# A change to a kernel

A Trainium2 kernel in Tile. Each change is traced through the code before it is run; then its result is given, and at the end why.

## The inputs

From the reference program:

~~~python
D_MODEL = 1024
BATCH = 1
SEQ = 256
DEPTH = 1
MIX_WIDTH = D_MODEL
POOL_WIDTH = MIX_WIDTH // 2
POOL_WINDOWS = (2, 4, 8, 16)
N_POOL_GROUPS = len(POOL_WINDOWS)
POOL_GROUP_DIM = POOL_WIDTH // N_POOL_GROUPS
ATTN_WIDTH = MIX_WIDTH - POOL_WIDTH
HEAD_DIM = 64
N_ATTN_HEADS = ATTN_WIDTH // HEAD_DIM
DILATED_BRANCHES = ((128, 1), (512, 4), (2048, 16))
ATTN_BLOCK = 128
IN_WIDTH = POOL_WIDTH + 3 * ATTN_WIDTH
N_REL_BUCKETS = 32
REL_MAX_EXACT = N_REL_BUCKETS // 2
REL_MAX_DISTANCE = 2048
N_EXPERTS = 32
TOP_K = 4
D_EXPERT = D_MODEL
SWIGLU_LIMIT = 7.0
SWIGLU_ALPHA = 1.702
MOE_BLOCK = 128
PLE_DIM = 256
NORM_EPS = 1e-6
NEG_INF = -1e30
DEPTH_2 = 2
EPS = 1e-6
ROPE_THETA = 10000.0
NEG_INF_2 = -1e30
D_FF = 2816
N_BRANCH = 3
MIX_WIDTH_2 = 512
MLA_HEADS = 8
MLA_Q_RANK = 256
MLA_KV_RANK = 128
MLA_NOPE = 64
MLA_ROPE = 32
MLA_V = 64
MLA_QK = MLA_NOPE + MLA_ROPE
ATTN_BLOCK_Q = 128
GDN_HEADS = 4
GDN_DK = 128
GDN_DV = 128
GDN_CONV = 4
GDN_CHUNK = 64
MOBA_HEADS = 8
def setup_inputs(seed=0):
    out = dict(first_inputs(seed))
    for name, value in second_inputs(seed + 1).items():
        if name != "x":
            out[name + "_2"] = value
    return out
def setup_inputs(seed=0):
    import zlib
    import numpy as np
    out = dict(_drawn_inputs(seed))
    spreads = {}
    factors = {'b_gate_up': 8.0,
     'b_down': 8.0,
     'g_ple': 5.631,
     'ffa_norm_2': 4.241,
     'mix_norm_2': 3.331,
     'mla_cq_norm_2': 8.0,
     'mla_ckv_norm_2': 8.0,
     'mla_q_norm_2': 8.0,
     'mla_k_norm_2': 8.0,
     'gdn_out_norm_2': 7.176,
     'moba_q_norm_2': 8.0,
     'moba_k_norm_2': 8.0,
     'ffb_norm_2': 5.158}
    for name, (base, spread) in spreads.items():
        noise = np.random.default_rng([zlib.crc32(name.encode()), seed]).standard_normal(out[name].shape)
        drawn = base * np.exp(spread * noise) if base else spread * noise
        out[name] = jnp.asarray(drawn.astype(out[name].dtype))
    for name, factor in factors.items():
        out[name] = (out[name] * factor).astype(out[name].dtype)
    return out
~~~

## The kernel

This version passes the check below. Parts that the changes do not touch are left out, as marked.

~~~python
import math
from contextlib import ExitStack, contextmanager
import numpy as np
import concourse.bass as bass
import concourse.tile as tile
from concourse import mybir
F32 = mybir.dt.float32
F32R = mybir.dt.float32r
BF = mybir.dt.bfloat16
I32 = mybir.dt.int32
U32 = mybir.dt.uint32
U8 = mybir.dt.uint8
AF = mybir.ActivationFunctionType
OP = mybir.AluOpType
AX = mybir.AxisListType
PSUM = bass.MemoryType.PSUM
DRAM = bass.MemoryType.DRAM
P = 128
S = 256
D = 1024
KD = D // P
E = 32
CAP = 64
T4 = 12
EPS = 1e-6
BIG = 1e30
DFF = 2816
SLOTS = 16
WARM = 14
BANKS = {"mm": 4, "at": 2, "gd": 2}
LEVELS = (1, 2, 4, 8, 16, 32, 64)
def consts():
    i = np.arange(P)
    r, c = i[:, None], i[None, :]
    parts = {
        "ident": np.eye(P),
        "upper": r <= c,
        "before": r < c,
        "ones": np.ones((P, P)),
        "mask_t": np.where(c < r, -BIG, 0.0),
        "causal": np.where(c > r, -BIG, 0.0),
        "iota64": np.broadcast_to(np.arange(CAP), (P, CAP)),
        "iota32": np.broadcast_to(np.arange(E), (P, E)),
    }
    for name, half in (("mla", 16), ("moba", 32)):
        pos = np.arange(S, dtype=np.float32)
        freq = np.float32(10000.0) ** (-np.arange(half, dtype=np.float32) * np.float32(2.0) / np.float32(2 * half))
        ang = pos[:, None] * freq[None, :].astype(np.float32)
        for fn, t in (("cos", np.cos(ang)), ("sin", np.sin(ang))):
# ... lines 50 to 52 left out
    off, at = {}, 0
# ... lines 54 to 58 left out
    t = np.arange(S)
    for g, w in enumerate((2, 4, 8, 16)):
        cnt = np.minimum(t + 1, w).astype(np.float32)
        m = (t[:, None] <= t[None, :]) & (t[:, None] > t[None, :] - w)
# ... lines 63 to 79 left out
CONST, OFF = consts()
GAINS = [("g_mix", "g_mix", 0, KD), ("pool_scale", "pool_scale", 0, 4), ("g_ffn", "g_ffn", 0, KD), ("g_ple", "g_ple", 0, KD),
         ("g_final", "g_final", None, KD)]
for _l in range(2):
    GAINS += [((n, _l), n + "_2", _l, w) for n, w in (("ffa_norm", KD), ("mix_norm", KD), ("ffb_norm", KD), ("mla_cq_norm", 2),
                                                     ("mla_ckv_norm", 1), ("gdn_out_norm", 1))]
GAINS += [("conv", "gdn_conv_2", None, 96)]
def layout(a):
    gains = np.concatenate([(a[n] if l is None else a[n][l]).reshape(-1, P) for _, n, l, _ in GAINS]).T
    turned = lambda v: v.T.reshape(-1, P, S).transpose(1, 0, 2).reshape(P, -1)
    bgu = a["b_gate_up"][0].reshape(E, 4, 512).transpose(1, 0, 2).reshape(4 * E, 512)
    out = {"l_gains": gains, "l_x": turned(a["x"][0]), "l_p": turned(a["p"][0, 0]), "l_bgu": bgu}
    return {k: np.ascontiguousarray(v) for k, v in out.items()}
class Net:
    def __init__(self, tc, a):
        self.tc, self.nc, self.a = tc, tc.nc, a
    def setup(self, ctx):
        nc, a = self.nc, self.a
        self.dram = ctx.enter_context(self.tc.tile_pool(name="dram", bufs=1, space=DRAM))
        self.keep = ctx.enter_context(self.tc.tile_pool(name="keep", bufs=1))
        self.x2 = self.keep.tile([P, 2, D], F32, name="x2")
        self.ps = ctx.enter_context(self.tc.tile_pool(name="ps", bufs=1, space=PSUM))
        self.ring = ctx.enter_context(self.tc.tile_pool(name="ring", bufs=3))
        k = self.keep
        self.zero = k.tile([P, 512], BF, name="zero")
        nc.gpsimd.memset(self.zero, 0.0)
        self.ready(AF.Exp)
        b = self.bank("gd")
        for _ in range(WARM):
            nc.tensor.matmul(b, self.zero[:, :P], self.zero, start=True, stop=True)
        self.cm = k.tile([P, CONST["c_main"].shape[1]], F32, name="cm")
        self.c = {n: self.cm[:, o:o + w] for n, (o, w) in OFF.items()}
        self.ident = self.c["ident"]
        cols = k.tile([P, sum(g[-1] for g in GAINS)], F32, name="cols")
        nc.scalar.dma_start(cols, a["l_gains"])
        nc.scalar.dma_start(self.cm[:, :P], a["c_main"][:, :P])
        self.cols, at = {}, 0
        for key, _, _, n in GAINS:
# ... lines 118 to 120 left out
    def ready(self, f):
        t = self.keep.tile([P, 1], F32, name="ready", tag="ready", bufs=2)
        self.nc.scalar.activation(t, self.zero[:, :1], f)
    def slot(self, dt=F32):
        return self.big.tile([P, 2048], dt, name="slot", tag="slot")
    def bank(self, kind="at"):
        return self.ps.tile([P, 512], F32, name="bank_" + kind, tag=kind, bufs=BANKS[kind])
    def gain(self, name):
        return lambda b: self.cols[name][:, b:b + 1]
    def consts2(self):
        nc, k = self.nc, self.keep
        self.cols["first_ffa"] = k.tile([P, KD], F32, name="first_ffa")
        nc.vector.tensor_mul(self.cols["first_ffa"], self.cols["g_final"], self.cols["ffa_norm", 0])
        for n, c in (("identb", "ident"), ("causb", "causal"), ("maskb", "mask_t")):
            t = k.tile([P, P], BF, name=n)
            nc.vector.tensor_copy(t, self.c[c])
            setattr(self, n, t)
    def rsqrt(self, pool, v, n, name):
        nc = self.nc
        s = pool.tile([P, n], I32, name=name + "_s", tag=f"rs_s{n}", bufs=2)
        nc.vector.tensor_scalar(s, v.bitcast(I32), 1, None, op0=OP.logical_shift_right)
        y = pool.tile([P, n], F32, name=name + "_y", tag=f"rs_y{n}", bufs=4)
        nc.vector.tensor_scalar(y.bitcast(I32), s, -1.0, float(0x5F3759DF), op0=OP.mult, op1=OP.add)
        t = pool.tile([P, n], F32, name=name + "_t", tag=f"rs_t{n}", bufs=2)
        for _ in range(3):
# ... lines 146 to 150 left out
    def rstd(self, pool, x, name, keep=None):
        return self.rms(pool, self.squares(pool, x, name), name, keep)
    def squares(self, pool, x, name):
        nc = self.nc
        ss = pool.tile([P, 2], F32, name=name + "_ss", tag="ss", bufs=2)
        for t in range(2):
            junk = pool.tile([P, D], F32, name=name + "_j", tag="junk", bufs=1)
            nc.scalar.activation(junk, x[:, t, :], AF.Square, accum_out=ss[:, t:t + 1])
        return ss
    def rms(self, pool, ss, name, keep=None):
        nc = self.nc
        v = pool.tile([P, 2], F32, name=name + "_v", tag="ssv", bufs=2)
        nc.vector.tensor_scalar(v, ss, 1.0 / D, EPS, op0=OP.mult, op1=OP.add)
        return self.rsqrt(keep or pool, v, 2, name)
    def row_bcast(self, bank, cols, n):
        nc = self.nc
        nc.tensor.matmul(bank, cols.to_broadcast([P, P]), self.ident, start=True, stop=True)
    def chunk(self, src, kk, n, between=()):
        nc = self.nc
        src = src if isinstance(src, list) else [src]
        step = min(kk, max(1, 2048 // n))
        half = max(1, 1024 // n)
        out = []
        for k0 in range(0, kk, step):
            m = min(step, kk - k0)
            st = self.ring.tile([P, 2048], F32, name="st", tag="st")
            v = st[:, :m * n].rearrange("p (k f) -> p k f", f=n)
            at = 0
            for ap in src:
                w = half if between else m
                for k1 in range(0, m, w):
                    i = nc.sync.dma_start(v[:, k1:k1 + w, at:at + ap.shape[1]],
                                          ap[(k0 + k1) * P:(k0 + k1 + w) * P, :].rearrange("(k p) f -> p k f", p=P))
                    self.loads.append(i)
                    if between:
                        between.pop(0)()
                at += ap.shape[1]
            for k1 in range(0, m, half):
                hm = min(half, m - k1)
                if self.wsp is None:
                    wh = self.slot(F32R)
                    wh, wl = wh[:, :1024], wh[:, 1024:]
                else:
                    wh = self.wsp.tile([P, 1024], F32R, name="wh", tag="wh")
                    wl = self.wsp.tile([P, 1024], F32R, name="wl", tag="wl")
                wh = wh[:, :hm * n].rearrange("p (k f) -> p k f", f=n)
                wl = wl[:, :hm * n].rearrange("p (k f) -> p k f", f=n)
                nc.scalar.copy(wh, v[:, k1:k1 + hm, :])
                nc.vector.tensor_sub(wl, v[:, k1:k1 + hm, :], wh.bitcast(F32))
                out += [(wh[:, k, :], wl[:, k, :]) for k in range(hm)]
        return out
    def dense(self, outs, xh, xl, w, start=True, stop=True, k0=0, ts=(0, 1)):
        nc = self.nc
        n = len(w)
        for k, (wh, wl) in enumerate(w):
            for t in ts:
                out = outs[t]
                sl = slice(t * P, (t + 1) * P)
                a, b = xh[:, k0 + k, sl], xl[:, k0 + k, sl]
                nc.tensor.matmul(out, a, wh, start=start and k == 0, stop=False)
                nc.tensor.matmul(out, a, wl, start=False, stop=False)
                nc.tensor.matmul(out, b, wh, start=False, stop=stop and k == n - 1)
    def dense_t(self, outs, xh, xl, w):
        nc = self.nc
        n = len(w)
        for k, (wh, wl) in enumerate(w):
            for f, out in enumerate(outs):
                a, b = wh[:, f * P:(f + 1) * P], wl[:, f * P:(f + 1) * P]
                kw = dict(skip_group_check=True)
                nc.tensor.matmul(out, a, xh[:, k, :], start=k == 0 and f % 2 == 0, stop=False, **kw)
                nc.tensor.matmul(out, a, xl[:, k, :], start=False, stop=False, **kw)
                nc.tensor.matmul(out, b, xh[:, k, :], start=False, stop=k == n - 1, **kw)
    def banks(self, n, w=512):
        return [self.bank("mm")[:, :w] for _ in range(n)]
    def halves(self):
        b = self.banks(2)
        return [b[f // 2][:, f % 2 * S:(f % 2 + 1) * S] for f in range(4)]
    def turn(self, x, nb, xh, xl, gain=None, b0=0, kinds=("at", "gd")):
        nc = self.nc
        x = x if isinstance(x, list) else [x[:, t, :] for t in range(2)]
# ... lines 231 to 250 left out
    def behind(self, *ins):
        with ExitStack() as s:
            for i in ins:
                s.enter_context(self.tc.issue_after(i.ins))
            yield
    def attention(self, pool, heads, scores, vals, oh, ol, bias=None, scale=None, kinds=("at",)):
        nc = self.nc
        kw = dict(skip_group_check=True)
        for h0 in range(0, heads, 2):
            kind = kinds[h0 // 2 % len(kinds)]
            es, ts = [], []
            for h in (h0, h0 + 1):
# ... lines 263 to 269 left out
                e = pool.tile([P, 3 * P], F32, name="at_e", tag="at_e", bufs=3)
# ... lines 271 to 274 left out
                m = pool.tile([P, 2], F32, name="at_m", tag="at_m", bufs=4)
# ... lines 276 to 279 left out
                l = pool.tile([P, 2], F32, name="at_l", tag="at_l", bufs=4)
# ... lines 281 to 283 left out
                r = pool.tile([P, 2], F32, name="at_r", tag="at_r", bufs=4)
# ... lines 285 to 288 left out
            for e in es:
# ... lines 290 to 292 left out
                eT = pool.tile([P, 3 * P], F32, name="at_t", tag="at_t", bufs=2)
# ... lines 294 to 304 left out
    def mixer1(self, x):
        nc, a = self.nc, self.a
        self.wsp = None
        with self.tc.tile_pool(name="m1", bufs=1, reuse_waits="tile") as pool:
# ... lines 309 to 311 left out
            def tokens_in(k0):
                nc.sync.dma_start(xt[:, k0:k0 + 4, :], turned[:, k0:k0 + 4, :])
                for k in range(k0, k0 + 4):
                    g = self.gain("g_mix")(k)
                    nc.scalar.activation(xh[:, k, :], xt[:, k, :], AF.Copy, scale=g)
                    nc.vector.scalar_tensor_tensor(xl[:, k, :], xt[:, k, :], g, xh[:, k, :].bitcast(F32), op0=OP.mult,
                                                   op1=OP.subtract)
            def x_in():
                for t in range(2):
                    nc.sync.dma_start(x[:, t, :], a["x"][0][t * P:(t + 1) * P, :])
# ... lines 322 to 329 left out
            rrow = pool.tile([P, S], F32, name="rrow")
# ... lines 331 to 342 left out
            def tokens(i):
                w = self.chunk(w_in[:, i * 512:(i + 1) * 512], KD, 512)
                y = vu[:, i // 3]
                bks = self.banks(2)
                self.dense(bks, xh, xl, w)
                for t, bk in enumerate(bks):
                    nc.scalar.activation(y[:, t, :], bk, AF.Copy, scale=r[:, t:t + 1])
                return y
            v = tokens(3)
            with self.tc.issue_after(self.loads[-1].ins):
# ... lines 353 to 356 left out
                wr = self.first.tile([P, KD, E], F32, name="wr")
                nc.sync.dma_start(wr, a["w_router"][0].rearrange("(k p) e -> p k e", p=P))
                brt = self.first.tile([P, E], F32, name="brt")
                nc.sync.dma_start(brt, a["b_router"][0:1, :].to_broadcast([P, E]))
                nc.sync.dma_start(self.cm[:, P:], a["c_main"][:, P:])
                self.bgu = self.pre.tile([P, 512], F32, name="bgu")
                nc.sync.dma_start(self.bgu, a["l_bgu"])
                self.bdn = self.pre.tile([E, D], F32, name="bdn", tag="bdn")
                nc.sync.dma_start(self.bdn, a["b_down"][0])
                self.masks = self.keep.tile([P, 14, P // 2], U8, name="masks")
# ... lines 367 to 370 left out
            def scores(h):
                o = (h % 2) * 64
                return qT[o:o + 64, h // 2, :], kT[o:o + 64, h // 2, :]
# ... lines 374 to 377 left out
            for g in range(4):
# ... lines 379 to 382 left out
                pt = pool.tile([P, S], F32, name="pt", tag="pt", bufs=2)
# ... lines 384 to 392 left out
            ss = pool.tile([P, 4], F32, name="ss4")
            hT = by_token(self.slot())
            for c in range(2):
# ... lines 396 to 404 left out
                for t in range(2):
                    junk = pool.tile([P, D], F32, name="rj", tag="junk", bufs=1)
# ... lines 407 to 410 left out
            self.lg = self.first.tile([P, 2, E], F32, name="lg")
# ... lines 412 to 430 left out
    def distances(self, pool):
        nc, a = self.nc, self.a
        rb = pool.tile([33, 8], F32, name="rb")
        nc.vector.memset(rb[32:33, :], 1.0)
        nc.scalar.dma_start(rb[:32, :], a["rel_bias"])
        oh = pool.tile([33, 384], F32, name="oh")
# ... lines 437 to 439 left out
        br = pool.tile([8, 384], F32, name="br")
        nc.vector.tensor_copy(br, bb[:8, :384])
        row = self.dram.tile([8, P, 384], F32, name="bias_128")
# ... lines 443 to 451 left out
    def route(self, pool, x):
# ... lines 453 to 456 left out
        G = keep.tile([P, 2, E], F32, name="G")
        rank = keep.tile([P, 2, E], F32, name="rank")
        M = pool.tile([P, 2, E], F32, name="M")
        sm = lambda shape, name, dt=F32: pool.tile([P] + shape, dt, name=name)
        mx, ix, ixf = sm([2, 8], "mx"), sm([2, 8], "ix", U32), sm([2, 8], "ixf")
# ... lines 462 to 467 left out
        eq = pool.tile([P, 2, 4, E], F32, name="eq")
# ... lines 469 to 474 left out
        nc.tensor.matmul(bk[:, :E], c["before"], M[:, 0, :], start=True, stop=True, skip_group_check=True)
        nc.tensor.matmul(bk[:, E:2 * E], c["before"], M[:, 1, :], start=False, stop=False, skip_group_check=True)
        nc.tensor.matmul(bk[:, E:2 * E], c["ones"], M[:, 0, :], start=False, stop=True, skip_group_check=True)
        for t in range(2):
            nc.tensor.matmul(bk[:1, 2 * E:3 * E], c["ones"][:, :1], M[:, t, :], start=False, stop=t == 1, skip_group_check=True)
# ... lines 480 to 483 left out
        most, mf = keep.tile([1, 1], I32, name="most"), pool.tile([1, 1], F32, name="most_f")
# ... lines 485 to 489 left out
        over = keep.tile([P, 2, E], F32, name="over")
        nc.vector.scalar_tensor_tensor(flat(over), flat(rank), float(CAP), flat(G), op0=OP.is_ge, op1=OP.mult)
        return G, rank, over, most
    def places(self, e0, r, rank):
        oh = self.pre.tile([P, 2, 2, CAP], F32, name="oh", tag="oh", bufs=2)
        for t in range(2):
            for o in range(2):
                self.nc.vector.tensor_scalar(oh[:, t, o, :], self.c["iota64"], rank[:, t, e0 + o:e0 + o + 1], r[:, t:t + 1],
                                             op0=OP.is_equal, op1=OP.mult)
        return oh
    def moe(self, x):
        nc, tc, r = self.nc, self.tc, self.r2
        first = self.biases(0)
        with tc.tile_pool(name="rt", bufs=1, reuse_waits="tile") as pool:
# ... lines 504 to 509 left out
        with tc.tile_pool(name="moe", bufs=1, reuse_waits="tile") as pool:
# ... lines 511 to 521 left out
    def down_bias(self, pool, G):
# ... lines 523 to 526 left out
        GT = pool.tile([E, S], F32, name="GT", tag="gt", bufs=1)
# ... lines 528 to 534 left out
    def rest(self, x, r, over, most):
        nc, a, tc, x2 = self.nc, self.a, self.tc, self.x2
        n = nc.values_load(most[0:1, 0:1], min_val=0, max_val=S)
        with tc.tile_pool(name="rest", bufs=1, reuse_waits="tile") as pool, tc.If(n > CAP):
            for t in range(2):
                hT = pool.tile([P, KD, P], F32, name="hT", tag="hT")
# ... lines 541 to 547 left out
                at = pool.tile([P, 1], F32, name="at", tag="at")
                nc.vector.memset(at, 0.0)
                with tc.For_i(0, E, 1) as e:
                    one = bass.ds(e, 1)
                    sel = pool.tile([P, E], F32, name="sel", tag="sel")
                    nc.vector.scalar_tensor_tensor(sel, self.c["iota32"], at, over[:, t, :], op0=OP.is_equal, op1=OP.mult)
                    gc = pool.tile([P, 1], F32, name="gc", tag="gc")
                    nc.vector.tensor_reduce(gc, sel, axis=AX.X, op=OP.add)
                    nc.vector.tensor_scalar(at, at, 1.0, None, op0=OP.add)
                    aT = pool.tile([P, KD, P], F32, name="aT", tag="aT")
                    for c in range(2):
                        cols = [slice(i * D + c * 512, i * D + (c + 1) * 512) for i in range(2)]
                        bias = pool.tile([P, 2, 512], F32, name="bias", tag="bias")
# ... lines 561 to 563 left out
                        for k in range(KD):
                            w = pool.tile([P, 2, 512], F32, name="w", tag="w")
# ... lines 566 to 570 left out
                        s = pool.tile([P, 512], F32, name="s", tag="s")
# ... lines 572 to 583 left out
                    for k in range(KD):
                        w = pool.tile([P, 2, 512], F32, name="w", tag="w")
# ... lines 586 to 592 left out
    def share(self, new=False):
        ring = len(self.turns) >= SLOTS if new else self.turns.pop(0)
        self.turns.append(ring)
        return self.ring.tile([P, 2048], F32, name="st", tag="st") if ring else self.slot()
# ... lines 597 to 609 left out
    def prefetch(self, n):
        with self.tc.issue_after(self.loads[-1].ins):
            for _ in range(n):
                self.fetch()
    def next_w(self):
        if not self.ahead:
            self.fetch()
        return self.ahead.pop(0)
    def biases(self, e):
        nc, b = self.nc, self.banks(2)
        for q in range(4):
            ro = (q % 2) * CAP
            sel = self.ident[:, q * E + e:q * E + e + 1].to_broadcast([P, CAP])
            nc.tensor.matmul(b[q // 2][ro:ro + CAP], sel, self.bgu, start=True, stop=False, skip_group_check=True)
        return b
    def pair(self, pool, e0, x, oh, G, rank, first):
        nc, c, x2 = self.nc, self.c, self.x2
        xe = pool.tile([P, KD, 2, CAP], F32, name="xe", tag="xe", bufs=2)
# ... lines 628 to 640 left out
        go = pool.tile([P, 2, 3, CAP], F32, name="go", tag="go", bufs=2)
        ya, yb = self.bank("at"), self.bank("at")
        for o in range(2):
# ... lines 644 to 655 left out
            g = pool.tile([P, 512], F32, name="g", tag="g", bufs=1)
            nc.vector.tensor_scalar(g, gb, 7.0, None, op0=OP.min)
            u = pool.tile([P, 512], F32, name="u", tag="u", bufs=1)
            nc.vector.tensor_scalar(u, ub, 7.0, -7.0, op0=OP.min, op1=OP.max)
            sg = pool.tile([P, 512], F32, name="sg", tag="sg", bufs=1)
            nc.scalar.activation(sg, g, AF.Sigmoid, scale=1.702)
            nc.vector.tensor_mul(g, g, sg)
            nc.vector.scalar_tensor_tensor(u, u, 1.0, g, op0=OP.add, op1=OP.mult)
            tb = self.bank("gd")
            for b in range(4):
                nc.tensor.transpose(tb[:, b * P:(b + 1) * P], u[:, b * P:(b + 1) * P], self.ident)
            aT = pool.tile([P, 4, 2, CAP], F32, name="aT", tag="aT", bufs=1)
            nc.scalar.copy(aT.rearrange("p a b c -> p (a b c)"), tb)
            for k in range(0, KD, 2):
                w = self.next_w()
# ... lines 671 to 677 left out
        ys = [pool.tile([P, 512], F32, name="ys", tag=n, bufs=1) for n in ("g", "sg")]
        nc.scalar.copy(ys[0], ya)
        nc.vector.tensor_copy(ys[1], yb)
        tb = self.bank("gd")
        for h in range(2):
            for t in range(2):
                nc.tensor.transpose(tb[:, h * S + t * P:h * S + (t + 1) * P], go[:, t, h:h + 2, :], self.ident)
        gt = pool.tile([P, 2, S], F32, name="gt", tag="gt", bufs=1)
        nc.scalar.copy(gt.rearrange("p a b -> p (a b)"), tb)
        for h in range(2):
            for t in range(2):
# ... lines 689 to 692 left out
    def embedded(self):
        nc, a = self.nc, self.a
        pt = self.pre.tile([P, 2, S], F32, name="pt", tag="bdn")
# ... lines 696 to 700 left out
        for h in range(2):
            for t, bk in enumerate(self.banks(2)):
                for k in range(2):
                    nc.tensor.matmul(bk, pt[:, k, t * P:(t + 1) * P], w[:, k, h * 512:(h + 1) * 512], start=k == 0, stop=k == 1)
                nc.scalar.copy(pr[:, t, h * 512:(h + 1) * 512], bk)
        return pr
    def ple(self, pool, x, pr):
        nc, a = self.nc, self.a
        w_gate = a["w_ple_gate"][0]
        with self.tc.issue_after(self.loads[-1].ins):
            w = self.chunk(w_gate[:, :512], KD, 512)
        xh, xl = (self.slot(F32R).rearrange("p (k s) -> p k s", s=S) for _ in range(2))
        self.turn(x, KD, xh, xl, self.gain("g_ple"))
        ss = pool.tile([P, 2], F32, name="ss3", tag="ss")
        for t in range(2):
            junk = pool.tile([P, D], F32, name="xe", tag="xe", bufs=2)
            nc.scalar.activation(junk, x[:, t, :], AF.Square, accum_out=ss[:, t:t + 1])
        r = self.rms(pool, ss, "r3")
        for h in range(2):
            if h:
                w = self.chunk(w_gate[:, 512:], KD, 512)
            bks = self.banks(2)
            self.dense(bks, xh, xl, w)
            for t, (n, bk) in enumerate(zip(("u", "sg"), bks)):
                sg = pool.tile([P, 512], F32, name="sg", tag=n, bufs=1)
                nc.scalar.activation(sg, bk, AF.Sigmoid, scale=r[:, t:t + 1])
                nc.vector.tensor_mul(sg, sg, pr[:, t, h * 512:(h + 1) * 512])
                xs = x[:, t, h * 512:(h + 1) * 512]
                nc.vector.tensor_add(xs, xs, sg)
    def final_norm(self, pool, x):
        nc, small = self.nc, self.small
        gf = pool.tile([P, D], F32, name="gf")
        nc.gpsimd.dma_start(gf, self.a["g_final"][None, :].to_broadcast([P, D]))
        normed = pool.tile([P, 2, D], F32, name="normed")
        v = small.tile([P, 2, 2], F32, name="v4", tag="v4")
        for t in range(2):
            nc.vector.tensor_mul(normed[:, t, :], x[:, t, :], gf)
            for i, y in enumerate((x, normed)):
                junk = small.tile([P, D], F32, name="sq4", tag="junk", bufs=1)
                nc.scalar.activation(junk, y[:, t, :], AF.Square, accum_out=v[:, i, t:t + 1])
        nc.vector.tensor_scalar(v, v, 1.0 / D, None, op0=OP.mult)
        nc.vector.tensor_scalar(v[:, 0, :], v[:, 0, :], EPS, None, op0=OP.add)
        nc.vector.scalar_tensor_tensor(v[:, 1, :], v[:, 0, :], EPS, v[:, 1, :], op0=OP.mult, op1=OP.add)
        r = self.rsqrt(small, v.rearrange("p i t -> p (i t)"), 4, "r4")
        for t in range(2):
            nc.gpsimd.tensor_scalar(x[:, t, :], normed[:, t, :], r[:, t:t + 1], None, op0=OP.mult)
        return r[:, 2:]
    def ffn(self, x, l, name, final=False, out=None):
        nc, a, tc = self.nc, self.a, self.tc
        w_in, w_out = a[name + "_w_in_2"][l], a[name + "_w_out_2"][l]
        with tc.tile_pool(name="ff", bufs=1, reuse_waits="tile") as pool:
            xh = pool.tile([P, KD, S], F32R, name="xh")
            xl = pool.tile([P, KD, S], F32R, name="xl")
            turned = self.turn(x, KD, xh, xl, self.gain("first_ffa" if final else (name + "_norm", l)))
            nb = DFF // P
            uh = pool.tile([P, nb, S], F32R, name="uh")
            ul = pool.tile([P, nb, S], F32R, name="ul")
            for f0 in range(0, DFF, 512):
                n = min(512, DFF - f0)
                m = n // P
                s = pool.tile([P, 4, S], F32, name="sg", tag="sg", bufs=2)
                for half in range(2):
                    w = self.chunk(w_in[:, half * DFF + f0:half * DFF + f0 + n], KD, n)
                    bs = [b.rearrange("p (f s) -> p f s", s=S) for b in self.banks(m // 2)]
                    self.dense_t([bs[f // 2][:, f % 2, :] for f in range(m)], xh, xl, w)
                    if f0 == half == 0:
                        with self.behind(*turned):
                            r = self.final_norm(pool, x) if final else self.rstd(self.small, x, "rf")
                        rh = self.small.tile([P, 2], F32, name="rf_h", tag="rf_h")
# ... lines 770 to 773 left out
                        rrow = pool.tile([P, 1, S], F32, name="rrow")
                        row = nc.vector.tensor_copy(rrow[:, 0, :], rb[:, :S])
                    for f, b in zip(range(0, m, 2), bs):
                        v = s[:, f:f + 2, :]
                        if half == 0:
                            nc.vector.tensor_tensor(v, b, rrow.to_broadcast([P, 2, S]), OP.mult)
                            nc.scalar.activation(v, v, AF.Silu)
                        else:
# ... lines 782 to 785 left out
            for c in range(2):
                ob = self.banks(2)
                for k0 in range(0, nb, 8):
                    kk = min(8, nb - k0)
                    w = self.chunk(w_out[k0 * P:(k0 + kk) * P, c * 512:(c + 1) * 512], kk, 512)
                    self.dense(ob, uh, ul, w, start=k0 == 0, stop=k0 + kk == nb, k0=k0)
                for t in range(2):
                    xs = x[:, t, c * 512:(c + 1) * 512]
                    nc.vector.scalar_tensor_tensor(xs, ob[t], rh[:, t:t + 1], xs, op0=OP.mult, op1=OP.add)
                    if out is not None:
                        nc.sync.dma_start(out[t * P:(t + 1) * P, c * 512:(c + 1) * 512], xs)
        return row
    def block2(self, x, out):
        tc = self.tc
        with (tc.tile_pool(name="small", bufs=2, reuse_waits="tile") as self.small,
              tc.tile_pool(name="tab", bufs=1, reuse_waits="tile") as tab,
              tc.tile_pool(name="wsp", bufs=3, reuse_waits="tile") as self.wsp):
            for l in range(2):
                begun = self.ffn(x, l, "ffa", l == 0)
                m = Mixer(self, x, l)
                with self.behind(begun):
                    m.tables(tab)
                with tc.tile_pool(name="mx", bufs=1, reuse_waits="tile") as pool:
                    m.run(pool)
                self.ffn(x, l, "ffb", out=out if l else None)
class Mixer:
    def __init__(self, net, x, l):
        self.n, self.nc, self.a, self.c, self.x, self.l = net, net.nc, net.a, net.c, x, l
        self.w_in = net.a["w_in_2"][l]
    def t2(self, tag, shape=(512,), dt=F32):
        t = self.pool.tile([P, 512], dt, name=tag, tag=tag, bufs={"g": 18, "gate": 3}[tag])
        if len(shape) == 3:
            return t[:, :math.prod(shape)].rearrange("p (h j i) -> p h j i", h=shape[0], i=shape[2])
        if len(shape) == 2:
            return t[:, :shape[0] * shape[1]].rearrange("p (a b) -> p a b", b=shape[1])
        return t[:, :shape[0]]
    def t4(self, shape, dt=F32):
        t = self.pool.tile([P, 1024], dt, name="t4", tag="t4", bufs=T4)
        n = shape[0] * shape[1]
        return t[:, :n].rearrange("p (a b) -> p a b", b=shape[1])
    def junk(self, n):
        return self.n.small.tile([P, D], F32, name="jk", tag="junk", bufs=1)[:, :n]
    def sm(self, n, name, bufs=1):
        return self.pool.tile([P, n], F32, name=name, tag=name, bufs=bufs)
    def cols(self, c0, n):
        return self.w_in[:, c0:c0 + n]
    def tables(self, tab):
        net, nc, a, c, l = self.n, self.nc, self.a, self.c, self.l
        row = {}
        for n, d in (("mla_q_norm_2", 96), ("mla_k_norm_2", 96), ("moba_q_norm_2", 64), ("moba_k_norm_2", 64),
                     ("gdn_a_log_2", 4), ("gdn_dt_bias_2", 4)):
            row[n] = tab.tile([P, d], F32, name=n)
            nc.scalar.dma_start(row[n], a[n][l:l + 1, :].to_broadcast([P, d]))
        self.al, self.dt = row["gdn_a_log_2"], row["gdn_dt_bias_2"]
        self.rot = {}
        for kind, half, o in (("mla", 16, 64), ("moba", 32, 0)):
            for n in "qk":
                t = tab.tile([P, 4, 2, half], F32, name=f"rot_{kind}_{n}")
                g = row[f"{kind}_{n}_norm_2"]
                for i, (fn, k) in enumerate((("cos", 0), ("sin", 0), ("cos", 1), ("sin", 1))):
                    nc.vector.tensor_tensor(t[:, i], c[f"{fn}_{kind}"].rearrange("p (t d) -> p t d", d=half),
                                            g[:, None, o + k * half:o + (k + 1) * half].to_broadcast([P, 2, half]), OP.mult)
                self.rot[kind + n] = t
        qk = tab.tile([P, 96], F32, name="qk")
        nc.vector.memset(qk, 1.0)
        nc.vector.tensor_mul(qk[:, :64], row["mla_q_norm_2"][:, :64], row["mla_k_norm_2"][:, :64])
        b = net.bank()
        nc.tensor.transpose(b[:96, :P], qk, net.ident)
        self.nope = tab.tile([96, 1], F32, name="nope")
        nc.vector.tensor_copy(self.nope, b[:96, 0:1])
    def run(self, pool):
        self.pool = pool
        net, nc, l = self.n, self.nc, self.l
        self.xh = pool.tile([P, KD, S], F32R, name="xh", tag="xh")
        self.xl = pool.tile([P, KD, S], F32R, name="xl", tag="xl")
        net.turn(self.x, KD, self.xh, self.xl, net.gain(("mix_norm", l)))
        self.r = net.rstd(net.small, self.x, "rm")
        self.rh = self.sm(2, "rh")
# ... lines 864 to 871 left out
    def first(self):
        net, nc = self.n, self.nc
        self.zc = self.pool.tile([P, 2, 424], F32, name="zc")
        w = net.chunk([self.cols(0, 416), self.cols(1952, 8)], KD, 424)
        bs = net.banks(2, 424)
        net.dense(bs, self.xh, self.xl, w)
        for t, b in enumerate(bs):
            nc.scalar.activation(self.zc[:, t, :], b, AF.Copy, scale=self.r[:, t:t + 1])
    def gdn_conv(self):
        net, nc, c, l = self.n, self.nc, self.c, self.l
        rb = net.bank("gd")
        for t in range(2):
            net.row_bcast(rb[:, t * P:(t + 1) * P], self.r[:, t:t + 1], P)
        rrow = self.sm(S, "rrow")
        nc.vector.tensor_copy(rrow, rb[:, :S])
        eb = self.sm(8, "eb").rearrange("p (t h) -> p t h", h=4)
        nc.scalar.activation(eb, self.zc[:, :, 416:420], AF.Exp, scale=-1.0)
        beta = self.sm(8, "beta").rearrange("p (t h) -> p t h", h=4)
        nc.vector.tensor_scalar(eb, eb, 1.0, None, op0=OP.add)
# ... lines 891 to 893 left out
        nc.vector.tensor_tensor(v.rearrange("p (t h) -> p t h", h=4), self.zc[:, :, 420:424],
                                self.dt[:, None, :].to_broadcast([P, 2, 4]), OP.add)
        av = self.sm(8, "sav")
        nc.vector.scalar_tensor_tensor(av, v, -1.0, v, op0=OP.mult, op1=OP.max)
        e = self.sm(8, "se")
        nc.scalar.activation(e, av, AF.Exp, scale=-1.0)
        den = self.sm(8, "sden")
        nc.vector.tensor_scalar(den, e, 2.0, None, op0=OP.add)
# ... lines 902 to 906 left out
        p = self.sm(8, "sp")
        nc.vector.tensor_scalar(p, z2, 1.0 / 17.0, None, op0=OP.mult)
        for k in range(7, 0, -1):
            nc.vector.scalar_tensor_tensor(p, p, 1.0 / (2 * k + 1), z2, op0=OP.add, op1=OP.mult)
        nc.vector.scalar_tensor_tensor(p, p, 1.0, z, op0=OP.add, op1=OP.mult)
        nc.vector.tensor_scalar(v, v, 0.0, None, op0=OP.max)
        nc.vector.scalar_tensor_tensor(p, p, 2.0, v, op0=OP.mult, op1=OP.add)
        ea = self.sm(4, "ea")
        nc.scalar.activation(ea, self.al, AF.Exp)
        g = self.sm(8, "sg").rearrange("p (t h) -> p t h", h=4)
        nc.vector.scalar_tensor_tensor(g, p.rearrange("p (t h) -> p t h", h=4), -1.0,
                                       ea[:, None, :].to_broadcast([P, 2, 4]), op0=OP.mult, op1=OP.mult)
        gb = net.bank("gd")
        for t in range(2):
            nc.tensor.matmul(gb[:, t * 4:t * 4 + 4], c["upper"], g[:, t, :], start=True, stop=True)
        gc, ngc = self.sm(8, "gc"), self.sm(8, "ngc")
        nc.vector.tensor_copy(gc, gb[:, :8])
        nc.vector.tensor_scalar(ngc, gc, -1.0, None, op0=OP.mult)
        self.e1 = self.sm(4, "e1")
        nc.scalar.activation(self.e1, gc[:, 4:8], AF.Exp)
        self.gc, self.ngc, self.g = gc, ngc, g
        self.qk = [[], []]
        self.w = [self.t2("g", (4, P)) for _ in range(2)]
        sb = net.bank("gd")
        for i in range(3):
            w = net.chunk(self.cols(416 + 512 * i, 512), KD, 512)
            bs = net.halves()
            net.dense_t(bs, self.xh, self.xl, w)
            for h, b in enumerate(bs):
                cx = self.t2("g", (S + 3,))
                nc.gpsimd.memset(cx[:, :3], 0.0)
                nc.vector.tensor_mul(cx[:, 3:], b, rrow)
                y = self.t2("g", (S,))
                tap = lambda s: net.gain("conv")((l * 4 + s) * 12 + i * 4 + h)
                nc.scalar.activation(y, cx[:, 0:S], AF.Copy, scale=tap(0))
                for s in range(1, 4):
                    nc.vector.scalar_tensor_tensor(y, cx[:, s:s + S], tap(s), y, op0=OP.mult, op1=OP.add)
                th = self.t2("g", (S,))
                nc.scalar.activation(th, y, AF.Tanh, scale=0.5)
                if i < 2:
                    if h % 2 == 0:
                        self.qk[i].append(self.t2("g", (2, S)))
                    d = self.qk[i][-1][:, h % 2, :]
                    nc.vector.scalar_tensor_tensor(d, th, 1.0, y, op0=OP.add, op1=OP.mult)
                    sq = self.t2("g", (S,))
                    nc.scalar.activation(sq, d, AF.Square)
                    for t in range(2):
                        k = i * 8 + t * 4 + h
                        nc.tensor.matmul(sb[:, k:k + 1], sq[:, t * P:(t + 1) * P], c["ones"][:, 0:1], start=True, stop=True)
                else:
                    nc.vector.scalar_tensor_tensor(th, th, 1.0, y, op0=OP.add, op1=OP.mult)
                    tb = net.bank("gd")
                    for t in range(2):
                        nc.tensor.transpose(tb[:, t * P:(t + 1) * P], th[:, t * P:(t + 1) * P], net.ident)
                    for t in range(2):
                        nc.scalar.activation(self.w[t][:, h, :], tb[:, t * P:(t + 1) * P], AF.Copy,
                                             scale=wv[:, t * 4 + h:t * 4 + h + 1])
            if i == 1:
                ss = self.sm(16, "l2s")
                nc.vector.tensor_scalar(ss, sb[:, :16], 4.0 * EPS, None, op0=OP.add)
                rk = net.rsqrt(net.small, ss, 16, "l2")
                self.rq = self.sm(8, "rq")
                nc.vector.tensor_scalar(self.rq, rk[:, :8], float(P ** -0.5), None, op0=OP.mult)
                rk, ss = rk[:, 8:], ss[:, 8:]
                self.cb = self.sm(8, "cb")
                nc.vector.scalar_tensor_tensor(self.cb, rk, -1.0, rk, op0=OP.mult, op1=OP.mult)
                nc.vector.tensor_mul(self.cb, self.cb, bf)
                wv = self.sm(8, "wv")
                nc.vector.scalar_tensor_tensor(wv, ss, -0.5, rk, op0=OP.mult, op1=OP.mult)
    def gdn_delta(self):
        net, nc, c = self.n, self.nc, self.c
        q = lambda h, t: self.qk[0][h // 2][:, h % 2, t * P:(t + 1) * P]
        k = lambda h, t: self.qk[1][h // 2][:, h % 2, t * P:(t + 1) * P]
        four = lambda col: col[:, :, None].to_broadcast([P, 4, P])
        heads = lambda b: b.rearrange("p (h j) -> p h j", j=P)
        flat = lambda x: x.rearrange("p h j -> p (h j)")
        def blocks(x, lv, s):
            return x.rearrange("p h (j s i) -> p h j s i", s=2, i=2 ** lv)[:, :, :, s, :]
        def put(x, xt, lv, z, zt):
            for d, v, m, s in ((x, z, lv, 0), (xt, zt, 7 + lv, 1)):
                if v is None:
                    continue
                n = 64 >> lv
                mask = net.masks[:, m, :].rearrange("p (j i) -> p j i", j=n)[:, None, :, :]
                nc.vector.copy_predicated(blocks(d, lv, s), mask.to_broadcast([P, 4, n, 2 ** lv]), v)
        NT, X, XT, QD = [], [], [], []
        for t in range(2):
            sl = slice(t * 4, t * 4 + 4)
            R = net.bank("gd")
            kw = dict(skip_group_check=True)
            nc.tensor.matmul(R, net.identb, net.maskb[:, None, :].to_broadcast([P, 4, P]), start=True, stop=False, **kw)
            for h in range(4):
                nc.tensor.matmul(R[:, h * P:(h + 1) * P], self.g[:, t, h:h + 1].to_broadcast([P, P]), c["upper"],
                                 start=False, stop=True, **kw)
            D = self.t2("g", (4, P))
# ... lines 1002 to 1009 left out
            G = net.bank("gd")
            for h in range(4):
                nc.tensor.matmul(G[:, h * P:(h + 1) * P], k(h, t), k(h, t), start=True, stop=True)
            nt = self.t2("g", (4, P))
            nc.vector.tensor_mul(flat(nt), G, flat(D))
            tb = net.bank("gd")
            for h in range(4):
                nc.tensor.transpose(tb[:, h * P:(h + 1) * P], nt[:, h, :], net.ident)
            xx, xt = self.t2("g", (4, P)), self.t2("g", (4, P))
            idb = net.ident[:, None, :].to_broadcast([P, 4, P])
            nc.gpsimd.tensor_copy(xx, idb)
            nc.gpsimd.tensor_copy(xt, idb)
            put(xx, xt, 0, blocks(heads(tb), 0, 0), blocks(nt, 0, 1))
            NT.append(nt), X.append(xx), XT.append(xt)
            QK = net.bank("gd")
            for h in range(4):
                nc.tensor.matmul(QK[:, h * P:(h + 1) * P], k(h, t), q(h, t), start=True, stop=True)
            nc.vector.tensor_mul(flat(D), QK, flat(D))
            QD.append(D)
            if t == 0:
                tb = net.bank("gd")
                for h in range(4):
                    nc.tensor.transpose(tb[:, h * P:(h + 1) * P], k(h, 0), net.ident)
                kdec = self.t2("g", (4, P))
                nc.vector.tensor_tensor(kdec, heads(tb), four(kd), OP.mult)
        ys = [self.t2("g", (4, P)) for _ in range(2)]
        for y in ys:
            nc.gpsimd.memset(y, 0.0)
        for lv in range(1, 7):
            w = 2 ** lv
            for t in range(2):
                Y = net.bank("gd")
                for h in range(4):
                    nc.tensor.matmul(Y[:, h * 64:(h + 1) * 64], NT[t][:, h, :], blocks(X[t], lv, 0)[:, h], start=True,
                                     stop=True)
                compact = lambda b, o: b[:, o:o + S].rearrange("p (h j i) -> p h j i", h=4, i=w)
                y = ys[t]
                nc.scalar.copy(blocks(y, lv, 0), compact(Y, 0))
                Z = net.bank("gd")
# ... lines 1049 to 1054 left out
        def four_mm(lhs, rhs):
            b = net.bank("gd")
            for h in range(4):
                nc.tensor.matmul(b[:, h * P:(h + 1) * P], lhs(h), rhs(h), start=True, stop=True)
            return b
        u0, st, rhs, u1, qs = (self.t2("g", (4, P)) for _ in range(5))
        nc.scalar.copy(flat(u0), four_mm(lambda h: XT[0][:, h, :], lambda h: self.w[0][:, h, :]))
        nc.scalar.copy(flat(st), four_mm(lambda h: kdec[:, h, :], lambda h: u0[:, h, :]))
        b = four_mm(lambda h: k(h, 1), lambda h: st[:, h, :])
        for h in range(4):
            nc.vector.scalar_tensor_tensor(rhs[:, h, :], b[:, h * P:(h + 1) * P], self.e1[:, h:h + 1], self.w[1][:, h, :],
                                           op0=OP.mult, op1=OP.add)
        nc.scalar.copy(flat(u1), four_mm(lambda h: XT[1][:, h, :], lambda h: rhs[:, h, :]))
        b = four_mm(lambda h: q(h, 1), lambda h: st[:, h, :])
        nc.vector.tensor_tensor(qs, heads(b), four(self.e1), OP.mult)
        self.go = []
        for t, u in ((0, u0), (1, u1)):
            b = four_mm(lambda h: QD[t][:, h, :], lambda h: u[:, h, :])
            o = self.t2("g", (4, P))
            if t == 0:
                nc.scalar.copy(flat(o), b)
            else:
                nc.vector.tensor_add(flat(o), flat(qs), b)
            self.go.append(o)
    def gdn_out(self):
        net, nc, l = self.n, self.nc, self.l
        w = net.chunk(self.cols(1960, 512), KD, 512)
        zz = []
        bs = net.banks(2)
        net.dense(bs, self.xh, self.xl, w)
        for t, b in enumerate(bs):
            th, z = self.t2("g"), self.t2("g")
            nc.scalar.activation(th, b, AF.Tanh, scale=self.rh[:, t:t + 1])
            nc.scalar.activation(z, b, AF.Copy, scale=self.r[:, t:t + 1])
            nc.vector.scalar_tensor_tensor(z, th, 1.0, z, op0=OP.add, op1=OP.mult)
            zz.append(z)
        ss = self.sm(8, "os")
        for t in range(2):
            for h in range(4):
                nc.scalar.activation(self.junk(P), self.go[t][:, h, :], AF.Square, accum_out=ss[:, t * 4 + h:t * 4 + h + 1])
        v = self.sm(8, "ov")
        nc.vector.tensor_mul(v, ss, self.rq)
# ... lines 1097 to 1101 left out
        for t in range(2):
            d = self.o_gdn[t]
            nc.vector.tensor_tensor(self.go[t], self.go[t],
                                    ro[:, t * 4:t * 4 + 4][:, :, None].to_broadcast([P, 4, P]), OP.mult)
            nc.vector.tensor_mul(d, d, zz[t])
        self.gon = self.sm(1, "gon")
        nc.vector.tensor_scalar(self.gon, net.gain(("gdn_out_norm", l))(0), 0.5, None, op0=OP.mult)
    def squares(self, x, ss):
        nc = self.nc
        h, d = x.shape[1:]
        sq = self.junk(h * d).rearrange("p (h d) -> p h d", d=d)
        nc.scalar.activation(sq, x, AF.Square)
        nc.vector.tensor_reduce(ss, sq, axis=AX.X, op=OP.add)
    def rope(self, x, tab):
        nc = self.nc
        heads, half = x.shape[2], x.shape[3] // 2
        x1, x2 = x[:, :, :, :half], x[:, :, :, half:]
        c1, s1, c2, s2 = (tab[:, i, :, None, :].to_broadcast([P, 2, heads, half]) for i in range(4))
        t = [self.t2("gate", (2, heads, half)) for _ in range(2)]
        nc.vector.tensor_tensor(t[0], x1, s1, OP.mult)
        nc.vector.tensor_tensor(t[1], x2, s2, OP.mult)
        nc.vector.tensor_tensor(x1, x1, c1, OP.mult)
        nc.vector.tensor_tensor(x2, x2, c2, OP.mult)
        nc.vector.tensor_tensor(x1, x1, t[1], OP.subtract)
        nc.vector.tensor_tensor(x2, x2, t[0], OP.add)
    def mla(self):
        net, nc, a, l, pool = self.n, self.nc, self.a, self.l, self.pool
# ... lines 1129 to 1143 left out
        q = pool.tile([P, 2, 8, 96], F32, name="mq", tag="mq")
        k = pool.tile([P, 2, 8, 96], F32, name="mk", tag="mk")
# ... lines 1146 to 1196 left out
    def moba(self):
        net, nc, pool = self.n, self.nc, self.pool
# ... lines 1199 to 1228 left out
        def scores(h):
            o = (h % 2) * 64
            return qT[o:o + 64, h // 2, :], kT[o:o + 64, h // 2, :]
        net.attention(pool, 8, scores, vv, *self.o_moba, scale=rq.rearrange("p (t h) -> p t h", h=8))
    def gate(self, b, h):
        net, nc = self.n, self.nc
        wg = net.chunk(self.cols(4008 + b * D + h * 512, 512), KD, 512)
        gbs = net.banks(2)
        net.dense(gbs, self.xh, self.xl, wg)
        th = [self.t2("gate") for _ in range(2)]
        for s, t, gb in zip(th, range(2), gbs):
            nc.scalar.activation(s, gb, AF.Tanh, scale=self.rh[:, t:t + 1])
        return th
    def join(self):
        net, nc, a, l, pool, x = self.n, self.nc, self.a, self.l, self.pool, self.x
# ... lines 1244 to 1260 left out
        mh = pool.tile([P, KD, S], F32R, name="mh", tag="xh")
        ml = pool.tile([P, KD, S], F32R, name="ml", tag="xl")
# ... lines 1263 to 1270 left out
def body(tc, a, out):
    nc = tc.nc
    with ExitStack() as ctx:
        n = Net(tc, a)
        n.setup(ctx)
        with tc.tile_pool(name="x1", bufs=1) as pool:
            x = pool.tile([P, 2, D], F32, name="x")
            n.first = pool
            with tc.tile_pool(name="big", bufs=SLOTS, reuse_waits="tile") as n.big, tc.tile_pool(name="pre", bufs=1) as n.pre:
# ... lines 1280 to 1283 left out
INS = [
# ... lines 1285 to 1290 left out
def kernel(**inputs):
# ... lines 1292 to 1298 left out
    for name, v in given.items():
        v = np.ascontiguousarray(v)
        arrays[f"in_{name}_dram"] = v
        args[name] = nc.dram_tensor(f"in_{name}_dram", v.shape, mybir.dt.from_np(v.dtype), kind="ExternalInput").ap()
    out = nc.dram_tensor("out_0_dram", (1, S, D), F32, kind="ExternalOutput").ap()
# ... lines 1304 to 1308 left out
~~~

## The check

Each version is built for the chip and then run in the instruction-level simulator with its race detector on. The run must end, and the outputs must be finite and agree with the reference within bounds. A version can fail by a data race, a semaphore race, a deadlock, NaN or inf, wrong values, a read of memory that it has not written, or a refusal by the build. The simulator fills memory that was never written with NaN and refuses most reads of bytes that still belong to an earlier tile. Tile gives a tile its slot at its first write; tiles of one tag take their slots in the order in which the code first writes them, while other ready work may be reordered; a deadlock over slots is found when the kernel is built. The race detector takes semaphore waits and drains, with what follows from them, as order. Queue order serves between TensorE's matmuls and transposes, except in the row-tile case below; on another engine it does not order a compute instruction's write after an earlier compute instruction's read, whatever the distance. It also counts as data races, when nothing orders them, two engines on one PSUM bank and 32-partition quadrant, reads included; two matmuls from different row tiles of one tiling mode into one bank and quadrant; and two Pool instructions in which different Q7 cores both read or both write the same 16 partitions, the cores being counted from each operand's start partition. A wait on an engine's compute instruction covers its earlier compute instructions. Most reads of SBUF or PSUM bytes last written under another tensor's name are refused, padding included.

## Change 1, to the kernel above

~~~diff
--- before.py
+++ after.py
@@ -22,6 +22,7 @@
 E = 32
 CAP = 64
 T4 = 12
+G2 = 15
 EPS = 1e-6
 BIG = 1e30
 DFF = 2816
@@ -813,7 +814,7 @@
         self.n, self.nc, self.a, self.c, self.x, self.l = net, net.nc, net.a, net.c, x, l
         self.w_in = net.a["w_in_2"][l]
     def t2(self, tag, shape=(512,), dt=F32):
-        t = self.pool.tile([P, 512], dt, name=tag, tag=tag, bufs={"g": 18, "gate": 3}[tag])
+        t = self.pool.tile([P, 512], dt, name=tag, tag=tag, bufs={"g": G2, "gate": 3}[tag])
         if len(shape) == 3:
             return t[:, :math.prod(shape)].rearrange("p (h j i) -> p h j i", h=shape[0], i=shape[2])
         if len(shape) == 2:
@@ -928,39 +929,43 @@
         self.qk = [[], []]
         self.w = [self.t2("g", (4, P)) for _ in range(2)]
         sb = net.bank("gd")
+        padded = [self.pool.tile([P, 2, S + 3], F32, name="padded", tag="padded", bufs=2) for _ in range(2)]
+        for cx in padded:
+            nc.gpsimd.memset(cx[:, :, :3], 0.0)
         for i in range(3):
             w = net.chunk(self.cols(416 + 512 * i, 512), KD, 512)
-            bs = net.halves()
-            net.dense_t(bs, self.xh, self.xl, w)
-            for h, b in enumerate(bs):
-                cx = self.t2("g", (S + 3,))
-                nc.gpsimd.memset(cx[:, :3], 0.0)
-                nc.vector.tensor_mul(cx[:, 3:], b, rrow)
-                y = self.t2("g", (S,))
-                tap = lambda s: net.gain("conv")((l * 4 + s) * 12 + i * 4 + h)
-                nc.scalar.activation(y, cx[:, 0:S], AF.Copy, scale=tap(0))
+            bs = [b.rearrange("p (f s) -> p f s", s=S) for b in net.banks(2)]
+            net.dense_t([b[:, f, :] for b in bs for f in range(2)], self.xh, self.xl, w)
+            for h, cx, b in zip((0, 2), padded, bs):
+                nc.vector.tensor_tensor(cx[:, :, 3:], b, rrow[:, None, :].to_broadcast([P, 2, S]), OP.mult)
+                y = self.t2("g", (2, S))
+                tap = lambda s, j: net.gain("conv")((l * 4 + s) * 12 + i * 4 + h + j)
+                for j in range(2):
+                    nc.scalar.activation(y[:, j, :], cx[:, j, 0:S], AF.Copy, scale=tap(0, j))
                 for s in range(1, 4):
-                    nc.vector.scalar_tensor_tensor(y, cx[:, s:s + S], tap(s), y, op0=OP.mult, op1=OP.add)
-                th = self.t2("g", (S,))
+                    for j in range(2):
+                        nc.vector.scalar_tensor_tensor(y[:, j, :], cx[:, j, s:s + S], tap(s, j), y[:, j, :], op0=OP.mult,
+                                                       op1=OP.add)
+                th = self.t2("g", (2, S))
                 nc.scalar.activation(th, y, AF.Tanh, scale=0.5)
                 if i < 2:
-                    if h % 2 == 0:
-                        self.qk[i].append(self.t2("g", (2, S)))
-                    d = self.qk[i][-1][:, h % 2, :]
-                    nc.vector.scalar_tensor_tensor(d, th, 1.0, y, op0=OP.add, op1=OP.mult)
-                    sq = self.t2("g", (S,))
-                    nc.scalar.activation(sq, d, AF.Square)
-                    for t in range(2):
-                        k = i * 8 + t * 4 + h
-                        nc.tensor.matmul(sb[:, k:k + 1], sq[:, t * P:(t + 1) * P], c["ones"][:, 0:1], start=True, stop=True)
+                    nc.vector.scalar_tensor_tensor(y, th, 1.0, y, op0=OP.add, op1=OP.mult)
+                    self.qk[i].append(y)
+                    nc.scalar.activation(th, y, AF.Square)
+                    for j in range(2):
+                        for t in range(2):
+                            k = i * 8 + t * 4 + h + j
+                            nc.tensor.matmul(sb[:, k:k + 1], th[:, j, t * P:(t + 1) * P], c["ones"][:, 0:1], start=True, stop=True)
                 else:
                     nc.vector.scalar_tensor_tensor(th, th, 1.0, y, op0=OP.add, op1=OP.mult)
                     tb = net.bank("gd")
-                    for t in range(2):
-                        nc.tensor.transpose(tb[:, t * P:(t + 1) * P], th[:, t * P:(t + 1) * P], net.ident)
-                    for t in range(2):
-                        nc.scalar.activation(self.w[t][:, h, :], tb[:, t * P:(t + 1) * P], AF.Copy,
-                                             scale=wv[:, t * 4 + h:t * 4 + h + 1])
+                    for j in range(2):
+                        for t in range(2):
+                            nc.tensor.transpose(tb[:, (2 * j + t) * P:(2 * j + t + 1) * P], th[:, j, t * P:(t + 1) * P], net.ident)
+                    for j in range(2):
+                        for t in range(2):
+                            nc.scalar.activation(self.w[t][:, h + j, :], tb[:, (2 * j + t) * P:(2 * j + t + 1) * P], AF.Copy,
+                                                 scale=wv[:, t * 4 + h + j:t * 4 + h + j + 1])
             if i == 1:
                 ss = self.sm(16, "l2s")
                 nc.vector.tensor_scalar(ss, sb[:, :16], 4.0 * EPS, None, op0=OP.add)
~~~

### Trace

1. The diff, hunk by hunk.
   - New constant `G2 = 15`.
   - `t2`: tag "g" goes from 18 slots to 15, each [P, 512] F32; "gate" stays at 3.
   - `gdn_conv`: two `padded` tiles [P, 2, 259], tag "padded", bufs 2, with columns 0..2 zeroed once on gpsimd instead of a `cx` per head.
   - The projection banks are viewed as [P, 2, 256], and the loop goes by head pairs h = 0, 2.
   - `y` and `th` become (2, S). For i < 2 the result is written into `y`, which is appended to `self.qk[i]`; the square is written into `th`.
   - For i = 2, one "gd" bank takes four transposes instead of two, and four scaled copies go into `self.w`.

2. Space. Tag "g" shrinks by 3 × 2048 = 6144 bytes per partition. "padded" adds 2 × 2080 = 4160 bytes, each slot of 2 × 259 × 4 = 2072 bytes being padded to 2080. The total falls, so no space refusal comes from here.

3. Projection banks. `net.banks(2)` gives two "mm" tiles, and `[b[:, f, :] for b in bs for f in range(2)]` lists four [P, 256] outputs: heads 0 and 1 in bank 0, heads 2 and 3 in bank 1. `dense_t` starts with `start=k == 0 and f % 2 == 0`, so the first matmul in each bank clears its bits and the odd head overwrites on clear bits. The Trainium skill's PSUM page states this for disjoint columns: the later group finds its bits clear and overwrites. `zip((0, 2), padded, bs)` pairs bank 0 with h = 0 and bank 1 with h = 2, so the mapping is kept.

4. Padded buffer. Are the first three columns written before they are read? `nc.gpsimd.memset(cx[:, :, :3], 0.0)` covers both j. Later, `cx[:, :, 3:]` is written for 256 columns. The tap s = 3 reads 3..258, the last legal column; s = 0 reads 0..255. On the trips i = 1 and 2, the vector write of 3.. follows the scalar read of 0..255 from the earlier trip; both name the same tile, so Tile records that dependency. No later instruction touches the zero columns, so they hold over all three trips.

5. Operands of the multiply: `b` is PSUM [P, 2, 256], `rrow[:, None, :].to_broadcast([P, 2, S])` is SBUF, and the output is SBUF. Only one PSUM tensor input is taken, which VectorE allows. The output runs are 256 elements with a row step of 259, aligned to 4 bytes.

6. Taps and sums. `tap(s, j)` indexes `(l*4+s)*12 + i*4 + h + j`; for i = 2, h = 2, j = 1 this is `(l*4+s)*12 + 11`, matching the old head 3. The lambda is called in the same trip, so late binding has no effect. The columns `k = i*8 + t*4 + h + j` run 0..15 with none repeated. Does overwriting `th` with the square lose a value? The combined `y` has already been computed from `th`, and the vector read and the scalar write are ordered through the same tile.

7. Value branch. `(2*j + t)*P` gives 0, 128, 256, 384, one full bank. The copies read the same four slices with `wv` column `t*4 + h + j`; `wv` is made at i = 1. `self.w[t][:, h + j, :]` covers heads 0..3 over the two trips. The values agree with the old code.

8. Slots of "g" during the convolution. At i = 0: per pair one `y` kept and one `th`. After i = 1, four `y` tiles are held. At i = 2, `w` adds two, plus transient `y` and `th`. That is 6 held and a few passing tiles, well under 15.

9. Slots of "g" in `gdn_delta`: which tiles are live when `ys` is first written by `nc.gpsimd.memset(y, 0.0)`?
   - `self.qk`: 4 tiles. Each holds both token blocks, and `k(h, 1)` and `q(h, 1)` are read after the level loop, for h = 0..3: all 4 are live.
   - `self.w`: 2, read in the `u0` and `rhs` lines after the loop.
   - `D`: 2, appended to `QD` and read in the final `for t, u` loop.
   - `nt`: 2, read in the loop as `NT[t][:, h, :]`.
   - `xx`: 2, read in the loop as `blocks(X[t], lv, 0)`.
   - `xt`: 2, read after the loop as `XT[0]`, `XT[1]`.
   - `kdec`: 1, read after the loop in the `st` line.

   The sum is 4 + 2 + 2 + 2 + 2 + 2 + 1 = 15. Then `ys` asks for 2 more, which makes 17. The old 18 slots held this; 15 do not. Lines 1002 to 1009 are left out and could only add tiles to this list.

10. Could some tile in that list be freed before `ys` needs its slot? The tiles `qk`, `w`, `D`, `xt` and `kdec` have last readers behind `u0` or later. Those are tiles of the same tag first written after `ys` in code order, so `u0` cannot take a slot before `ys` does. That leaves `nt` and `xx`, whose last readers are the `Y` matmuls at lv = 6. Could those run ahead, as ready work? Each writes `Y = net.bank("gd")`, and `BANKS["gd"]` is 2. The bank of lv = 1, t = 0 is freed only after `nc.scalar.copy(blocks(y, lv, 0), compact(Y, 0))`, which writes `ys[0]`. So at most two "gd" banks are used before the scheduler needs `ys[0]`. The first `Y` can run; the lv = 6 `Y` cannot. Lines 1049 to 1054 are left out, but they stand behind the same copy.

11. The cycle then closes: the memset of `ys[0]` waits for the release of one of 15 live tiles; the earliest release, of `NT[0]` or `X[0]`, waits for the lv = 6 matmul; that matmul waits for a "gd" bank; the bank waits for the copy into `ys[0]`. No schedule breaks it, since the first writes of a tag follow code order. `ys` is also not replaceable by the padded tiles, which lie under another tag.

12. Weighing. The rewritten convolution holds up in indices, banks and order; no data fault showed in it. The slot count is certain on every schedule and is met while building, before any value is computed. The forecast is a deadlock over the slots of tag "g": 17 tiles have to be alive together in `gdn_delta` and 15 slots are given.

Verdict before the run: it deadlocks (chance of passing: 3 in 100).

### Result

The version deadlocked.

~~~text
DeadlockException: Deadlock detected!
Tile g_8818 (needed by I-8820, InstMemset from kernel.py::1042) is waiting for a slot of tag 'g' (without tag= or offset=, a tile's tag is its name) of pool 'mx' (bufs=15); all of that tag's slots are held by g_7793, g_7794, g_7919, g_7937, g_8073, g_8091, g_8741, g_8756, g_8763, g_8764, g_8780, g_8788, g_8799, g_8806, g_8807.
Tile bank_mm_9852 (needed by I-9854, InstMatmult from kernel.py::211) is waiting for a slot of tag 'mm' of pool 'ps' (bufs=4); all of that tag's slots are held by bank_mm_9593, bank_mm_9594, bank_mm_9804, bank_mm_9805.
Tile st_9954 (needed by I-9955, InstDMACopy from kernel.py::183) is waiting for a slot of tag 'st' (without tag= or offset=, a tile's tag is its name) of pool 'ring' (bufs=3); all of that tag's slots are held by st_9842, st_9906, st_9944.
Tile wh_9848 (needed by I-9850, InstTensorCopy from kernel.py::199) is waiting for a slot of tag 'wh' (without tag= or offset=, a tile's tag is its name) of pool 'wsp' (bufs=3); all of that tag's slots are held by wh_9834, wh_9838, wh_9844.
If the tiles on a line above must be live at the same time, raise bufs= for their tag or give some of them another tag.
  line 1309, in kernel: with tile.TileContext(nc, schedule_with_timeline_sim=True) as tc:
~~~

## Trying a fix

Steps 9 to 11 found it: g_8818, the first of `ys`, needs a slot for the memset at 1042 while the 15 listed tiles are live; `G2 = 15` leaves two missing. `ys` can take the two "padded" slots, idle after the convolution, so 15 stays.

~~~diff
--- before.py
+++ after.py
@@ -1038,5 +1038,5 @@
                 kdec = self.t2("g", (4, P))
                 nc.vector.tensor_tensor(kdec, heads(tb), four(kd), OP.mult)
-        ys = [self.t2("g", (4, P)) for _ in range(2)]
+        ys = [self.pool.tile([P, 4, P], F32, name="padded", tag="padded", bufs=2)[:, :, :] for _ in range(2)]
         for y in ys:
             nc.gpsimd.memset(y, 0.0)
~~~

`ys` needs 512 floats and a "padded" slot has 518, so space does not grow. Its old readers, the convolution taps, finish before `gdn_delta` needs the slots. Then "g" peaks at 15; after the levels 11 stay, with `u0`, `st`, `rhs` and `u1` at most 15, and `self.w[0]` and `kdec` are free by `qs`. The main risk is another "g" tile in left-out lines 1049 to 1054, which looks unlikely. Chance of passing: 88 in 100.

The patched version passed the check.

The run confirms the one-line patch, which was not run on a chip: it cures the deadlock, and `G2 = 15` and the rewritten convolution stay. It also bears out the forecast's guess about lines 1049 to 1054. The convolution taps need not have finished when `ys` asks for the slots: the `memset` of each `ys` tile now waits for the last readers of a `padded` tile. Raising `G2` to 17 would meet the count of step 9, but no run tested that.

## Why change 1 failed

The rule comes from the account of Tile under "The check": a tile gets its slot at its first write, and the first writes of one tag follow code order. So no tile of a tag may need a slot whose release depends on a write to that same tile. Before the change, 18 slots of tag "g" stood above the 17 tiles counted in step 9.

On a chip. The build stops while the instructions are being ordered, so no program exists and nothing reaches a chip.

The trace in hindsight. Steps 9 to 11 decided it. The 15 printed holders settle the doubt about lines 1002 to 1009, which kept no further "g" tile alive.

Step 10, "have last readers behind `u0` or later", is false for `XT[0]` and `self.w[0]`: their last reader is the `four_mm` that feeds `u0`, so it runs before that write. They still cannot leave, because that matmul's "gd" bank comes after the loop's banks in tag order.

Step 4, "No later instruction touches the zero columns", is false: the taps s = 0, 1 and 2 read them; none of the printed lines writes them again.

Step 11, "not replaceable by the padded tiles, which lie under another tag", is false for a repair. The patched version gives `ys` that tag, whose two slots are large enough and whose last readers do not wait for `ys`.

Step 10 partly rested on the unseen lines 1049 to 1054. The patched version passed with the rewritten convolution in place, so the check found no second fault there.

To carry over. When a change cuts the slot count of a tag or keeps more of its tiles alive, count the tiles live at the widest point of the code that uses the tag. Where they outnumber the slots, check whether every read that would free a slot depends on the next tile's first write.
